# A change to a kernel

A Trainium2 kernel in Tile for eight cores. Each change is traced through the code before it is run; then its result is given, and at the end why.

## The inputs

From the reference program:

~~~python
D_MODEL = 2048
BATCH = 1
SEQ = 256
DEPTH = 1
CHUNK = 64
N_LEFT_CHUNKS = 8
BAND = (N_LEFT_CHUNKS + 1) * CHUNK
ATT_WIDTH = D_MODEL // 2
ATT_HEADS = 8
ATT_HEAD_DIM = ATT_WIDTH // ATT_HEADS
MAX_REL = 128
REL_SIZE = 2 * MAX_REL + 1
GRN_WIDTH = D_MODEL - ATT_WIDTH
GRN_HEADS = 8
GRN_KEY_DIM = GRN_WIDTH // GRN_HEADS
GRN_VAL_DIM = GRN_WIDTH // GRN_HEADS
MIX_WIDTH = ATT_WIDTH + GRN_WIDTH
IN_COLS = 3 * ATT_WIDTH + 4 * GRN_WIDTH
D_FF = -(-8 * D_MODEL // (3 * 256)) * 256
EPS = 1e-6
kernel_name = "hybrid_chunk_attn_hgrn2_block"
_drawn_inputs = setup_float32
def setup_float32(seed: int = 0) -> dict:
    key = jax.random.key(0)
    ks = jax.random.split(key, 16)
    f32 = jnp.float32
    x = jax.random.normal(ks[0], (BATCH, SEQ, D_MODEL), f32)
    norm1_gain = 1.0 + 0.02 * jax.random.normal(ks[1], (DEPTH, D_MODEL), f32)
    w_in = jax.random.normal(ks[2], (DEPTH, D_MODEL, IN_COLS), f32) * D_MODEL ** -0.5
    rel_bias = 0.1 * jax.random.normal(ks[3], (DEPTH, ATT_HEADS, REL_SIZE), f32)
    lower_bounds = 0.1 * jax.random.normal(ks[4], (DEPTH + 1, GRN_WIDTH), f32)
    grn_norm_gain = 1.0 + 0.02 * jax.random.normal(ks[5], (DEPTH, GRN_VAL_DIM), f32)
    attn_out_gain = 1.0 + 0.02 * jax.random.normal(ks[6], (DEPTH, ATT_WIDTH), f32)
    w_out = jax.random.normal(ks[7], (DEPTH, MIX_WIDTH, D_MODEL), f32) * MIX_WIDTH ** -0.5
    norm2_gain = 1.0 + 0.02 * jax.random.normal(ks[8], (DEPTH, D_MODEL), f32)
    w_gate = jax.random.normal(ks[9], (DEPTH, D_MODEL, D_FF), f32) * D_MODEL ** -0.5
    w_up = jax.random.normal(ks[10], (DEPTH, D_MODEL, D_FF), f32) * D_MODEL ** -0.5
    w_down = jax.random.normal(ks[11], (DEPTH, D_FF, D_MODEL), f32) * D_FF ** -0.5
    final_gain = 1.0 + 0.02 * jax.random.normal(ks[12], (D_MODEL,), f32)
    return {"x": x, "norm1_gain": norm1_gain, "w_in": w_in, "rel_bias": rel_bias,
            "lower_bounds": lower_bounds, "grn_norm_gain": grn_norm_gain,
            "attn_out_gain": attn_out_gain, "w_out": w_out, "norm2_gain": norm2_gain,
            "w_gate": w_gate, "w_up": w_up, "w_down": w_down, "final_gain": final_gain}
def setup_float32(seed=0):
    import zlib
    import numpy as np
    out = dict(_drawn_inputs(seed))
    spreads = {}
    factors = {'lower_bounds': 8.0,
     'grn_norm_gain': 6.814,
     'attn_out_gain': 4.566,
     'norm2_gain': 4.718,
     'final_gain': 2.903}
    for name, (base, spread) in spreads.items():
        noise = np.random.default_rng([zlib.crc32(name.encode()), seed]).standard_normal(out[name].shape)
        drawn = base * np.exp(spread * noise) if base else spread * noise
        out[name] = __import__('jax').numpy.asarray(drawn.astype(out[name].dtype))
    for name, factor in factors.items():
        out[name] = (out[name] * factor).astype(out[name].dtype)
    return out
def setup_inputs():
    return {k: jnp.asarray(v).astype(jnp.bfloat16) for k, v in setup_float32(0).items()}
~~~

## The kernel

This version passes the check below.

~~~python
import concourse.bass as bass
from concourse import mybir
BF = mybir.dt.bfloat16
F32 = mybir.dt.float32
U8 = mybir.dt.uint8
ACT = mybir.ActivationFunctionType
ALU = mybir.AluOpType
AXX = mybir.AxisListType.X
EPS = 1e-6
G8 = [list(range(8))]
A8 = ("core_a", "core_b", "hbm")
SCALE = 128 ** -0.5
def input_shard_spec():
    return {
        "rel_bias": (None, A8, None),
        "lower_bounds": (None, A8),
        "attn_out_gain": (None, A8),
        "w_out": (None, None, A8),
        "norm2_gain": (None, A8),
        "w_gate": (None, None, A8),
        "w_up": (None, None, A8),
        "w_down": (None, None, A8),
        "final_gain": (A8,),
    }
def kernel(tc, ins, outs):
    nc = tc.nc
    with tc.sbuf_pool(name="sb", bufs=1) as sb, tc.psum_pool(name="ps", bufs=8) as pp:
        _body(tc, nc, ins, outs, sb, pp)
def _body(tc, nc, ins, outs, sb, pp):
    def bank(dt=F32):
        return pp.tile([128, 512 if dt == F32 else 1024], dt, name="bank", tag="bank")
    def T(name, shape, dt=BF, tag=None):
        return sb.tile(shape, dt, name=name, **({"tag": tag} if tag else {}))
    V, A, P, PE, SP = nc.vector, nc.scalar, nc.gpsimd, nc.tensor, nc.sync
    A.preload_act_table_set("natural_log_exp_and_others")
    x = ins["x"][0]
    xs = T("xs", [128, 2, 2048])
    xsf = xs[:].rearrange("p h c -> p (h c)")
    xv = x.rearrange("(h p) c -> p h c", p=128)
    pid = SP.partition_id()
    par = pid % 2
    pr = pid // 2
    wv = ins["w_in"][0].rearrange("(k p) c -> p k c", p=128)
    winb = T("winb", [128, 3, 16, 256])
    win = [winb[:, r] for r in range(3)]
    wg_own = T("wgown", [128, 16, 128])
    tbase = [4096 - par * 1024, par * 1024, 5120 - par * 3072]
    qoff = [((pr + 3 - r) % 4) * 256 for r in range(3)]
    col = [SP.snap(tbase[r] + qoff[r]) for r in range(3)]
    gcol = SP.snap(pid * 128 + 6144)
    def load_win(r, k0, k1):
        SP.dma_start(out=win[r][:, k0:k1, :], in_=wv[:, k0:k1, bass.ds(col[r], 256)])
    for c in range(4):
        SP.dma_start(out=xs[:, :, c * 512:(c + 1) * 512], in_=xv[:, :, c * 512:(c + 1) * 512])
        load_win(0, 4 * c, 4 * c + 4)
    for r in (1, 2):
        for c in range(4):
            load_win(r, 4 * c, 4 * c + 4)
    xown_s = T("xown_s", [128, 2, 256])
    SP.dma_start(out=xown_s[:], in_=xv[:, :, bass.ds(SP.snap(pid * 256), 256)])
    for c in range(2):
        SP.dma_start(out=wg_own[:, 8 * c:8 * c + 8, :], in_=wv[:, 8 * c:8 * c + 8, bass.ds(gcol, 128)])
    wo = T("wo", [128, 16, 256])
    wov = ins["w_out"][0].rearrange("(k p) c -> p k c", p=128)
    for c in range(4):
        SP.dma_start(out=wo[:, 4 * c:4 * c + 4, :], in_=wov[:, 4 * c:4 * c + 4, :])
    wgu = T("wgu", [128, 16, 2, 704])
    gv = ins["w_gate"][0].rearrange("(k p) c -> p k c", p=128)
    uv = ins["w_up"][0].rearrange("(k p) c -> p k c", p=128)
    for c in range(8):
        SP.dma_start(out=wgu[:, 2 * c:2 * c + 2, 0, :], in_=gv[:, 2 * c:2 * c + 2, :])
        SP.dma_start(out=wgu[:, 2 * c:2 * c + 2, 1, :], in_=uv[:, 2 * c:2 * c + 2, :])
    wl = xsf[:, 0:2048].rearrange("p (k c) -> p k c", k=16)
    wd = winb[:].rearrange("p r k c -> p (r k c)").rearrange("p (r b c) -> p r b c", r=8, b=6)
    dv = ins["w_down"][0].rearrange("(r q) c -> r q c", q=704)
    g1 = T("g1", [128, 16])
    A.dma_start(out=g1[:], in_=ins["norm1_gain"][0].rearrange("(k p) -> p k", p=128))
    lbr = T("lbr", [128, 2])
    A.dma_start(out=lbr[:], in_=ins["lower_bounds"].rearrange("r p -> p r"))
    gn = T("gn", [128, 1])
    A.dma_start(out=gn[:], in_=ins["grn_norm_gain"].rearrange("o p -> p o"))
    ag = T("ag", [128, 1])
    A.dma_start(out=ag[:], in_=ins["attn_out_gain"].rearrange("o p -> p o"))
    g2 = T("g2", [128, 2])
    A.dma_start(out=g2[:], in_=ins["norm2_gain"][0].rearrange("(b p) -> p b", p=128))
    fg = T("fg", [128, 256])
    fgsrc = ins["final_gain"]
    A.dma_start(out=fg[:], in_=fgsrc[:].rearrange("(o c) -> o c", o=1).broadcast_to([128, 256]))
    rext = nc.dram_tensor("rext", [512], BF)
    rb = ins["rel_bias"][0]
    P.dma_start(out=rext[0:257].rearrange("(o c) -> o c", o=1), in_=rb[0:1, 0:257])
    P.dma_start(out=rext[257:512].rearrange("(c o) -> c o", o=1), in_=rb[0:1, 256:257].broadcast_to([255, 1]))
    hk = T("hk", [128, 2, 128])
    for b in range(2):
        src = rext[1 + 128 * b:1 + 128 * b + 128]
        hsrc = bass.AP(tensor=src.tensor, offset=src.offset, ap=[[1, 128], [1, 128]])
        P.dma_start(out=hk[:, b, :], in_=hsrc)
    identf = T("identf", [128, 128], F32)
    P.memset(identf[:], 0.0)
    P.affine_select(out=identf[:], in_=identf[:], compare_op=ALU.not_equal, fill=1.0, base=0,
                    pattern=[[-1, 128]], channel_multiplier=1)
    ident = T("ident", [128, 128])
    V.tensor_copy(ident[:], identf[:])
    anti = T("anti", [128, 128])
    P.memset(anti[:], 0.0)
    P.affine_select(out=anti[:], in_=anti[:], compare_op=ALU.not_equal, fill=128 ** 0.5, base=-127,
                    pattern=[[1, 128]], channel_multiplier=1)
    ones = T("ones", [128, 128])
    V.memset(ones[:], 1.0)
    ones8 = T("ones8", [8, 128], F32)
    V.memset(ones8[:], 1.0)
    mq = T("mq", [1, 128])
    V.memset(mq[:], 0.0)
    V.memset(mq[:, 0:64], 1.0)
    mk = T("mk", [1, 128])
    V.memset(mk[:], 0.0)
    V.memset(mk[:, 64:128], -1e30)
    cmf = T("cmf", [128, 128], F32)
    V.memset(cmf[:], 1.0)
    P.affine_select(out=cmf[:], in_=cmf[:], compare_op=ALU.is_ge, fill=0.0, base=0,
                    pattern=[[1, 128]], channel_multiplier=-1)
    cm = T("cm", [128, 128], U8)
    V.tensor_copy(cm[:], cmf[:])
    V.memset(cm[0:64, 64:128], 0)
    cmask = T("cmask", [128, 256], F32)
    V.memset(cmask[:], 1.0)
    for c in range(4):
        V.memset(cmask[:, 64 * c:64 * c + 1], 0.0)
    lbe = T("lbe", [128, 4], F32)
    V.tensor_tensor(lbe[:, 0:1], lbr[:, 1:2], lbr[:, 0:1], op=ALU.subtract)
    A.activation(lbe[:, 0:1], lbe[:, 0:1], ACT.Exp)
    V.tensor_scalar(lbe[:, 0:1], lbe[:, 0:1], 1.0, None, op0=ALU.add)
    V.reciprocal(lbe[:, 1:2], lbe[:, 0:1])
    V.tensor_scalar(lbe[:, 2:3], lbe[:, 1:2], -1.0, 1.0, op0=ALU.mult, op1=ALU.add)
    gnf = T("gnf", [128, 1], F32)
    V.tensor_copy(gnf[:], gn[:])
    agf = T("agf", [128, 1], F32)
    V.tensor_copy(agf[:], ag[:])
    epsb = T("epsb", [128, 1], F32)
    V.memset(epsb[:], EPS)
    def rsqrt_mean(out, in_, n, tmp):
        p = out.shape[0]
        A.activation(tmp, in_, ACT.Ln, bias=epsb[0:p, :], scale=1.0 / n)
        A.activation(out, tmp, ACT.Exp, scale=-0.5)
    xtb = T("xtb", [128, 2064], F32)
    xt = xtb[:, 0:2048].bitcast(BF).rearrange("p (k t) -> p k t", k=16)
    ss1 = T("ss1", [128, 2, 4], F32)
    junk = T("junk", [128, 512])
    for c in range(4):
        pt = bank(BF)
        ptv = pt[:].rearrange("p (k h t) -> p k h t", k=4, h=2)
        for k in range(4):
            for h in range(2):
                cc = (4 * c + k) * 128
                PE.transpose(ptv[:, k, h, :], xs[:, h, cc:cc + 128], ident[:])
        V.tensor_tensor(xt[:, 4 * c:4 * c + 4, :], pt[:].rearrange("p (k t) -> p k t", k=4),
                        g1[:, 4 * c:4 * c + 4].unsqueeze(2).broadcast_to([128, 4, 256]), op=ALU.mult)
        for h in range(2):
            A.activation(junk[:], xs[:, h, c * 512:(c + 1) * 512], ACT.Square, accum_out=ss1[:, h, c:c + 1])
    s1 = T("s1", [128, 2], F32)
    V.tensor_reduce(s1[:], ss1[:], axis=AXX, op=ALU.add)
    rs1 = T("rs1", [128, 2], F32)
    s1t = T("s1t", [128, 2], F32)
    rsqrt_mean(rs1[:], s1[:], 2048, s1t[:])
    rbp = bank()
    for h in range(2):
        PE.matmul(rbp[:, h * 128:(h + 1) * 128], lhsT=rs1[:, h:h + 1].broadcast_to([128, 128]),
                  rhs=identf[:], start=True, stop=True)
    rbc = T("rbc", [128, 256], F32)
    A.copy(rbc[:], rbp[:, 0:256])
    xo = T("xo", [128, 2, 2, 128], F32)
    vpid = V.partition_id()
    vpr = vpid // 2
    vq = [V.snap(((vpr + 3 - r) % 4) * 2) for r in range(3)]
    vp = [V.snap(((vpr + r + 1) % 4) * 2) for r in range(3)]
    sndb = T("sndb", [128, 3, 8, 256])
    rcvb = T("rcvb", [128, 3, 8, 256])
    snd = [sndb[:, r] for r in range(3)]
    rcv = [rcvb[:, r] for r in range(3)]
    loc = [T(f"loc{r}", [128, 2, 256]) for r in range(3)]
    for r in range(3):
        P.memset(snd[r], 0.0)
    mx = [T(f"mx{h}", [128, 2, 128]) for h in range(2)]
    mall = [T(f"mall{h}", [128, 8, 2, 128]) for h in range(2)]
    sa = [T(f"sa{h}", [1, 128], F32) for h in range(2)]
    saall = [T(f"saall{h}", [8, 128], F32) for h in range(2)]
    x2g = [T(f"x2g{h}", [128, 2, 128]) for h in range(2)]
    h2 = [T(f"h2{h}", [128, 8, 2, 128]) for h in range(2)]
    sx = [T(f"sx{h}", [1, 128], F32) for h in range(2)]
    sxall = [T(f"sxall{h}", [8, 128], F32) for h in range(2)]
    ff = [T(f"ff{h}", [128, 6, 128]) for h in range(2)]
    fall = [b[:].rearrange("p a b c -> p (a b c)")[:, 0:5120].rearrange("p (r b t) -> p r b t", r=8, b=5)
            for b in (sndb, rcvb)]
    fall5 = [wg_own[0:64, 8 * h:8 * h + 8, :] for h in range(2)]
    fin = [T(f"fin{h}", [128, 129], F32) for h in range(2)]
    finall = [xtb[:, 1032 * h:1032 * h + 1032].rearrange("p (r c) -> p r c", r=8) for h in range(2)]
    shared = [t[:] for t in [sndb, rcvb] + mall + saall + h2 + sxall + [wg_own, xtb]]
    with tc.collective(replica_groups=G8, shared_outs=shared, sems=17) as cc:
        sem = iter(cc.sems)
        def gather(dst, src, pattern="R p f -> S p R f", a2a=False):
            s = next(sem)
            kw = {"rearrange": pattern} if a2a else {"repeat": pattern}
            inc = cc.remote_dma_broadcast_einops(dst, src, remote_sem=s, **kw)
            cc.wait_inc(s, inc, acquire=[dst])
        for r in range(3):
            pj = bank()
            for b in range(2):
                for k in range(16):
                    PE.matmul(pj[:, b * 256:(b + 1) * 256], lhsT=win[r][:, k, b * 128:(b + 1) * 128],
                              rhs=xt[:, k, :], start=(k == 0), stop=(k == 15))
            V.tensor_tensor(snd[r][:, bass.ds(vq[r], 2), :], pj[:].rearrange("p (b t) -> p b t", b=2),
                            rbc[:].unsqueeze(1).broadcast_to([128, 2, 256]), op=ALU.mult)
            gather(rcv[r][:], snd[r][:], "R p S f -> S p R f", a2a=True)
        pxo = bank(BF)
        for h in range(2):
            for b in range(2):
                PE.transpose(pxo[:, (2 * h + b) * 128:(2 * h + b + 1) * 128],
                             xown_s[:, h, b * 128:(b + 1) * 128], ident[:])
        V.tensor_copy(xo[:].rearrange("p a b t -> p (a b t)"), pxo[:, 0:512])
        fq = T("fq", [128, 2, 256], F32)
        V.tensor_scalar(fq[:], rcv[0][:, bass.ds(vp[0], 2), :], -40.0, None, op0=ALU.max)
        def sigmoid(out, in_, tmp):
            A.activation(tmp, in_, ACT.Exp, scale=-1.0)
            A.activation(tmp, tmp, ACT.Ln, bias=1.0)
            A.activation(out, tmp, ACT.Exp, scale=-1.0)
        fs = T("fs", [128, 256], F32)
        tmp0 = T("tmp0", [128, 256], F32)
        sigmoid(fs[:], fq[:, 0, :], tmp0[:])
        ft = T("ft", [128, 256], F32)
        V.tensor_scalar(ft[:], fs[:], lbe[:, 2:3], lbe[:, 1:2], op0=ALU.mult, op1=ALU.add)
        kt = T("kt", [128, 256], F32)
        V.tensor_scalar(kt[:], ft[:], -1.0, 1.0, op0=ALU.mult, op1=ALU.add)
        lf = T("lf", [128, 256], F32)
        A.activation(lf[:], ft[:], ACT.Ln)
        bt = T("bt", [128, 256], F32)
        V.tensor_tensor_scan(bt[:], cmask[:], lf[:], 0.0, op0=ALU.mult, op1=ALU.add)
        qs = T("qs", [128, 256], F32)
        tmp1 = T("tmp1", [128, 256], F32)
        sigmoid(qs[:], fq[:, 1, :], tmp1[:])
        eb = T("eb", [128, 256], F32)
        A.activation(eb[:], bt[:], ACT.Exp)
        enb = T("enb", [128, 256], F32)
        A.activation(enb[:], bt[:], ACT.Exp, scale=-1.0)
        qf = T("qf", [128, 256], F32)
        V.tensor_tensor(qf[:], rcv[0][:, bass.ds(vp[0] + 1, 1), :].rearrange("p o t -> p (o t)"), qs[:], op=ALU.mult)
        qd = T("qd", [128, 256])
        V.tensor_tensor(qd[:], qf[:], eb[:], op=ALU.mult)
        kdf = T("kdf", [128, 256], F32)
        V.tensor_tensor(kdf[:], kt[:], enb[:], op=ALU.mult)
        kd = T("kd", [128, 256])
        A.copy(kd[:], kdf[:])
        kl = T("kl", [128, 256])
        ebl = eb[:].rearrange("p (c t) -> p c t", c=4)[:, :, 63:64]
        V.tensor_tensor(kl[:].rearrange("p (c t) -> p c t", c=4), kdf[:].rearrange("p (c t) -> p c t", c=4),
                        ebl.broadcast_to([128, 4, 64]), op=ALU.mult)
        klp = bank(BF)
        for h in range(2):
            PE.transpose(klp[:, h * 128:(h + 1) * 128], kl[:, h * 128:(h + 1) * 128], ident[:])
        klt = T("klt", [128, 2, 128])
        V.tensor_copy(klt[:].rearrange("p h k -> p (h k)"), klp[:, 0:256])
        at = T("at", [128, 2, 128])
        V.memset(at[:], 0.0)
        for h in range(2):
            ap_ = bank()
            PE.matmul(ap_[:, 0:128], lhsT=kd[:, h * 128:(h + 1) * 128], rhs=qd[:, h * 128:(h + 1) * 128],
                      start=True, stop=True)
            V.copy_predicated(at[:, h, :], cm[:], ap_[:, 0:128])
        V.tensor_copy(loc[1][:], rcv[1][:, bass.ds(vp[1], 2), :])
        qa, ka = loc[1][:, 0, :], loc[1][:, 1, :]
        pts = []
        for h in range(2):
            nk = 128 * (h + 1)
            sc = bank()
            for kb in range(h + 1):
                o = sc[:, kb * 128:(kb + 1) * 128]
                PE.matmul(o, lhsT=qa[:, h * 128:(h + 1) * 128], rhs=ka[:, kb * 128:(kb + 1) * 128],
                          start=True, stop=False)
                PE.matmul(o, lhsT=hk[:, h - kb, :], rhs=anti[:], start=False, stop=(kb != h))
                if kb == h:
                    PE.matmul(o, lhsT=mq[:], rhs=mk[:], start=False, stop=True)
            nm = T(f"nm{h}", [128, 1], F32)
            V.tensor_reduce(nm[:], sc[:, 0:nk], axis=AXX, op=ALU.max, negate=True)
            V.tensor_scalar(nm[:], nm[:], SCALE, None, op0=ALU.mult)
            pe_ = T(f"pe{h}", [128, nk], F32)
            rsum = T(f"rsum{h}", [128, 1], F32)
            A.activation(pe_[:], sc[:, 0:nk], ACT.Exp, bias=nm[:], scale=SCALE, accum_out=rsum[:])
            rinv = T(f"rinv{h}", [128, 1], F32)
            V.reciprocal(rinv[:], rsum[:])
            pb = T(f"pb{h}", [128, nk])
            V.tensor_scalar(pb[:], pe_[:], rinv[:], None, op0=ALU.mult)
            ptp = bank(BF)
            for kb in range(h + 1):
                PE.transpose(ptp[:, kb * 128:(kb + 1) * 128], pb[:, kb * 128:(kb + 1) * 128], ident[:])
            pt_ = T(f"pt{h}", [128, nk])
            A.copy(pt_[:], ptp[:, 0:nk])
            pts.append(pt_)
        gp = bank()
        for k in range(16):
            PE.matmul(gp[:, 0:256], lhsT=wg_own[:, k, :], rhs=xt[:, k, :], start=(k == 0), stop=(k == 15))
        gr = T("gr", [128, 256], F32)
        V.tensor_tensor(gr[:], gp[:, 0:256], rbc[:], op=ALU.mult)
        gc = T("gc", [128, 256], F32)
        V.tensor_scalar(gc[:], gr[:], -40.0, None, op0=ALU.max)
        gsg = T("gsg", [128, 256], F32)
        tmp2 = T("tmp2", [128, 256], F32)
        sigmoid(gsg[:], gc[:], tmp2[:])
        sg = T("sg", [128, 256], F32)
        V.scalar_tensor_tensor(sg[:], in0=gr[:], scalar=gnf[:], in1=gsg[:], op0=ALU.mult, op1=ALU.mult)
        for r in range(8):
            SP.dma_start(out=wd[:, r, 0:5, :], in_=dv[r, 0:640, :].rearrange("(b p) c -> p b c", p=128))
        SP.dma_start(out=wd[0:64, :, 5, :], in_=dv[:, 640:704, :].rearrange("r p c -> p r c"))
        V.tensor_copy(loc[2][:], rcv[2][:, bass.ds(vp[2], 2), :])
        vtp = bank(BF)
        for i in range(2):
            for h in range(2):
                PE.transpose(vtp[:, (2 * i + h) * 128:(2 * i + h + 1) * 128],
                             loc[2][:, i, h * 128:(h + 1) * 128], ident[:])
        vt = T("vt", [128, 2, 2, 128])
        V.tensor_copy(vt[:].rearrange("p a b c -> p (a b c)"), vtp[:, 0:512])
        vi, va = vt[:, 0], vt[:, 1]
        sts = [None]
        stf = None
        for c in range(3):
            up = bank()
            lo = 64 * (c % 2)
            PE.matmul(up[:, 0:128], lhsT=klt[lo:lo + 64, c // 2, :], rhs=vi[lo:lo + 64, c // 2, :],
                      start=True, stop=True)
            sb_ = T(f"stb{c}", [128, 128])
            if c == 0:
                nstf = T(f"stf{c}", [128, 128], F32)
                V.tensor_copy(nstf[:], up[:, 0:128])
            else:
                nstf = T(f"stf{c}", [128, 128], F32)
                V.scalar_tensor_tensor(nstf[:], in0=stf[:], scalar=eb[:, 64 * c + 63:64 * c + 64],
                                       in1=up[:, 0:128], op0=ALU.mult, op1=ALU.add)
            A.copy(sb_[:], nstf[:])
            stf = nstf
            sts.append(sb_)
        for h in range(2):
            oa = bank()
            for kb in range(h + 1):
                PE.matmul(oa[:, 0:128], lhsT=va[:, kb, :], rhs=pts[h][:, kb * 128:(kb + 1) * 128],
                          start=(kb == 0), stop=(kb == h))
            A.activation(mx[h][:, 0, :], oa[:, 0:128], ACT.Copy, scale=agf[:])
            sqa = T(f"sqa{h}", [128, 128])
            A.activation(sqa[:], oa[:, 0:128], ACT.Square)
            og = bank()
            PE.matmul(og[:, 0:128], lhsT=vi[:, h, :], rhs=at[:, h, :], start=True, stop=False)
            if h == 0:
                PE.matmul(og[:, 64:128], lhsT=sts[1][:], rhs=qd[:, 64:128], start=False, stop=True)
            else:
                PE.matmul(og[:, 0:64], lhsT=sts[2][:], rhs=qd[:, 128:192], start=False, stop=False)
                PE.matmul(og[:, 64:128], lhsT=sts[3][:], rhs=qd[:, 192:256], start=False, stop=True)
            sqo = T(f"sqo{h}", [128, 128])
            A.activation(sqo[:], og[:, 0:128], ACT.Square)
            sso = bank()
            PE.matmul(sso[:, 0:128], lhsT=ones[:], rhs=sqo[:], start=True, stop=True)
            osg = T(f"osg{h}", [128, 128], F32)
            V.tensor_tensor(osg[:], og[:, 0:128], sg[:, h * 128:(h + 1) * 128], op=ALU.mult)
            rso = T(f"rso{h}", [128, 128], F32)
            rst = T(f"rst{h}", [128, 128], F32)
            rsqrt_mean(rso[:], sso[:, 0:128], 128, rst[:])
            V.tensor_tensor(mx[h][:, 1, :], osg[:], rso[:], op=ALU.mult)
            gather(mall[h][:].rearrange("p r a t -> p r (a t)"), mx[h][:].rearrange("p a t -> p (a t)"))
            ssa = bank()
            PE.matmul(ssa[0:1, 0:128], lhsT=ones[:, 0:1], rhs=sqa[:], start=True, stop=True)
            V.tensor_copy(sa[h][:], ssa[0:1, 0:128])
            gather(saall[h][:], sa[h][:], "R p f -> S (R p) f")
        x2b = []
        for h in range(2):
            yo = bank()
            yv = yo[:].rearrange("p (s b t) -> p s b t", s=2, b=2)
            for s in (1, 0):
                for b in range(2):
                    for r in range(8):
                        PE.matmul(yv[:, s, b, :], lhsT=wo[:, 8 * s + r, b * 128:(b + 1) * 128],
                                  rhs=mall[h][:, r, s, :], start=(r == 0), stop=(r == 7))
            rp = bank()
            PE.matmul(rp[:, 0:128], lhsT=ones8[:], rhs=saall[h][:], start=True, stop=True)
            ra = T(f"ra{h}", [128, 128], F32)
            rat = T(f"rat{h}", [128, 128], F32)
            rsqrt_mean(ra[:], rp[:, 0:128], 1024, rat[:])
            rr = T(f"rr{h}", [128, 2, 128], F32, tag="rr")
            V.tensor_tensor(rr[:], yv[:, 1], xo[:, h], op=ALU.add)
            ta = T(f"ta{h}", [128, 2, 128], F32, tag="ta")
            V.tensor_tensor(ta[:], yv[:, 0], ra[:].unsqueeze(1).broadcast_to([128, 2, 128]), op=ALU.mult)
            x2 = T(f"x2{h}", [128, 2, 128])
            V.tensor_tensor(x2[:], ta[:], rr[:], op=ALU.add)
            V.tensor_tensor(x2g[h][:], x2[:], g2[:].unsqueeze(2).broadcast_to([128, 2, 128]), op=ALU.mult)
            gather(h2[h][:].rearrange("p r a t -> p r (a t)"), x2g[h][:].rearrange("p a t -> p (a t)"))
            sqx = T(f"sqx{h}", [128, 2, 128])
            A.activation(sqx[:], x2[:], ACT.Square)
            ssx = bank()
            for b in range(2):
                PE.matmul(ssx[0:1, 0:128], lhsT=ones[:, 0:1], rhs=sqx[:, b, :], start=(b == 0), stop=(b == 1))
            V.tensor_copy(sx[h][:], ssx[0:1, 0:128])
            gather(sxall[h][:], sx[h][:], "R p f -> S (R p) f")
            x2b.append(x2)
        r2s = []
        for h in range(2):
            rp = bank()
            PE.matmul(rp[:, 0:128], lhsT=ones8[:], rhs=sxall[h][:], start=True, stop=True)
            r2 = T(f"r2{h}", [128, 128], F32)
            r2t = T(f"r2t{h}", [128, 128], F32)
            rsqrt_mean(r2[:], rp[:, 0:128], 2048, r2t[:])
            r2s.append(r2)
        for h in range(2):
            r2 = r2s[h]
            bk = [bank(), bank(), bank()]
            def blk(i):
                return bk[i // 4][:, (i % 4) * 128:(i % 4 + 1) * 128]
            if h == 0:
                for c in range(8):
                    V.tensor_copy(wl[:, 2 * c:2 * c + 2, :].rearrange("p k (s f) -> p k s f", s=2),
                                  wgu[:, 2 * c:2 * c + 2, :, 640:704])
            for k in range(16):
                rhs = h2[h][:, k // 2, k % 2, :]
                lw = [wgu[:, k, 0, 128 * i:128 * i + 128] for i in range(4)]
                lw += [wgu[:, k, 1, 128 * i:128 * i + 128] for i in range(4)]
                lw += [wgu[:, k, 0, 512:640], wgu[:, k, 1, 512:640], wl[:, k, :]]
                for i in range(11):
                    PE.matmul(blk(i), lhsT=lw[i], rhs=rhs, start=(k == 0 and i % 4 == 0), stop=(k == 15), skip_group_check=True)
            for part, (n, gsl, usl, np_, f0) in enumerate((
                    (4, bk[0][:, 0:512], bk[1][:, 0:512], 128, 0),
                    (1, blk(8), blk(9), 128, 4),
                    (1, bk[2][0:64, 256:384], bk[2][64:128, 256:384], 64, 5))):
                rb_ = r2[0:np_, :].unsqueeze(1).broadcast_to([np_, n, 128])
                gs = xsf[0:np_, 2048:2048 + 256 * n].bitcast(F32).rearrange("p (n t) -> p n t", n=n)
                V.tensor_tensor(gs, gsl.rearrange("p (n t) -> p n t", n=n), rb_, op=ALU.mult)
                sl = T(f"sl{h}{part}", [np_, n, 128], F32, tag=f"sl{part}")
                A.activation(sl[:], gs, ACT.Silu)
                us = xsf[0:np_, 3072:3072 + 256 * n].bitcast(F32).rearrange("p (n t) -> p n t", n=n)
                V.tensor_tensor(us, usl.rearrange("p (n t) -> p n t", n=n), rb_, op=ALU.mult)
                V.tensor_tensor(ff[h][0:np_, f0:f0 + n, :], us, sl[:], op=ALU.mult)
            gather(fall[h][:].rearrange("p r a t -> p r (a t)"), ff[h][:, 0:5, :].rearrange("p a t -> p (a t)"))
            gather(fall5[h][:], ff[h][0:64, 5, :])
        for h in range(2):
            yd = bank()
            o = yd[:, 0:256]
            for b in range(2):
                PE.matmul(yd[:, b * 128:(b + 1) * 128], lhsT=x2b[h][:, b, :], rhs=ident[:], start=(b == 0), stop=False,
                          skip_group_check=True)
            for r in range(8):
                for b in range(5):
                    PE.matmul(o, lhsT=fall[h][:, r, b, :], rhs=wd[:, r, b, :], start=False, stop=False,
                              skip_group_check=True)
            for r in range(8):
                PE.matmul(o, lhsT=fall5[h][:, r, :], rhs=wd[0:64, r, 5, :], start=False, stop=(r == 7),
                          skip_group_check=True)
            jk = T(f"jk{h}", [128, 256], F32, tag="jk")
            A.activation(jk[:], o, ACT.Square, accum_out=fin[h][:, 128:129])
            V.tensor_tensor(fin[h][:, 0:128].bitcast(BF), o, fg[:], op=ALU.mult)
            gather(finall[h][:], fin[h][:])
            sf = T(f"sf{h}", [128, 1], F32)
            V.tensor_reduce(sf[:], finall[h][:, :, 128:129].rearrange("p r o -> p (r o)"),
                            axis=AXX, op=ALU.add)
            rf = T(f"rf{h}", [128, 1], F32)
            rft = T(f"rft{h}", [128, 1], F32)
            rsqrt_mean(rf[:], sf[:], 2048, rft[:])
            yo_ = xs[:, h, :].rearrange("p (r c) -> p r c", r=8)
            V.tensor_scalar(yo_, finall[h][:, :, 0:128].bitcast(BF), rf[:], None, op0=ALU.mult)
            SP.dma_start(out=outs[0][0, h * 128:(h + 1) * 128, :], in_=xs[:, h, :])
~~~

## The check

Each version is built for the chip and then run in the instruction-level simulator with its race detector on. The run must end, and the outputs must be finite and agree with the reference within bounds. A version can fail by a data race, a semaphore race, a deadlock, NaN or inf, wrong values, a read of memory that it has not written, or a refusal by the build. The simulator fills memory that was never written with NaN and refuses most reads of bytes that still belong to an earlier tile. Tile gives a tile its slot at its first write; tiles of one tag take their slots in the order in which the code first writes them, while other ready work may be reordered; a deadlock over slots is found when the kernel is built.

## Change 1, to the kernel above

~~~diff
--- before.py
+++ after.py
@@ -48,33 +48,43 @@
     qoff = [((pr + 3 - r) % 4) * 256 for r in range(3)]
     col = [SP.snap(tbase[r] + qoff[r]) for r in range(3)]
     gcol = SP.snap(pid * 128 + 6144)
-    def load_win(r, k0, k1):
-        SP.dma_start(out=win[r][:, k0:k1, :], in_=wv[:, k0:k1, bass.ds(col[r], 256)])
+    inflight = []
+    def load(out, in_, depth=4, after=()):
+        ins_ = SP.dma_start(out=out, in_=in_).ins
+        deps = list(after)
+        if len(inflight) >= depth:
+            deps.append(inflight[-depth])
+        for d in deps:
+            tc.add_manual_dep(ins_, d.name, mybir.DependencyInfo(mybir.DependencyClass.Sync,
+                                                                 mybir.DependencyReason.DATA), reason="load pacing")
+        inflight.append(ins_)
+        return ins_
+    def load_win(r, k0, k1, **kw):
+        load(win[r][:, k0:k1, :], wv[:, k0:k1, bass.ds(col[r], 256)], **kw)
     for c in range(4):
-        SP.dma_start(out=xs[:, :, c * 512:(c + 1) * 512], in_=xv[:, :, c * 512:(c + 1) * 512])
-        load_win(0, 4 * c, 4 * c + 4)
-    for r in (1, 2):
+        load(xs[:, :, c * 512:(c + 1) * 512], xv[:, :, c * 512:(c + 1) * 512], depth=8)
+    for r in range(3):
         for c in range(4):
             load_win(r, 4 * c, 4 * c + 4)
     xown_s = T("xown_s", [128, 2, 256])
-    SP.dma_start(out=xown_s[:], in_=xv[:, :, bass.ds(SP.snap(pid * 256), 256)])
-    for c in range(2):
-        SP.dma_start(out=wg_own[:, 8 * c:8 * c + 8, :], in_=wv[:, 8 * c:8 * c + 8, bass.ds(gcol, 128)])
+    load(xown_s[:], xv[:, :, bass.ds(SP.snap(pid * 256), 256)])
+    for c in range(4):
+        load(wg_own[:, 4 * c:4 * c + 4, :], wv[:, 4 * c:4 * c + 4, bass.ds(gcol, 128)])
     wo = T("wo", [128, 16, 256])
     wov = ins["w_out"][0].rearrange("(k p) c -> p k c", p=128)
-    for c in range(4):
-        SP.dma_start(out=wo[:, 4 * c:4 * c + 4, :], in_=wov[:, 4 * c:4 * c + 4, :])
+    for c in (2, 3, 0, 1):
+        load(wo[:, 4 * c:4 * c + 4, :], wov[:, 4 * c:4 * c + 4, :])
     wgu = T("wgu", [128, 16, 2, 704])
     gv = ins["w_gate"][0].rearrange("(k p) c -> p k c", p=128)
     uv = ins["w_up"][0].rearrange("(k p) c -> p k c", p=128)
     for c in range(8):
-        SP.dma_start(out=wgu[:, 2 * c:2 * c + 2, 0, :], in_=gv[:, 2 * c:2 * c + 2, :])
-        SP.dma_start(out=wgu[:, 2 * c:2 * c + 2, 1, :], in_=uv[:, 2 * c:2 * c + 2, :])
+        load(wgu[:, 2 * c:2 * c + 2, 0, :], gv[:, 2 * c:2 * c + 2, :])
+        load(wgu[:, 2 * c:2 * c + 2, 1, :], uv[:, 2 * c:2 * c + 2, :])
     wl = xsf[:, 0:2048].rearrange("p (k c) -> p k c", k=16)
     wd = winb[:].rearrange("p r k c -> p (r k c)").rearrange("p (r b c) -> p r b c", r=8, b=6)
     dv = ins["w_down"][0].rearrange("(r q) c -> r q c", q=704)
-    g1 = T("g1", [128, 16])
-    A.dma_start(out=g1[:], in_=ins["norm1_gain"][0].rearrange("(k p) -> p k", p=128))
+    g1r = T("g1r", [16, 128])
+    A.dma_start(out=g1r[:], in_=ins["norm1_gain"][0].rearrange("(k p) -> k p", p=128))
     lbr = T("lbr", [128, 2])
     A.dma_start(out=lbr[:], in_=ins["lower_bounds"].rearrange("r p -> p r"))
     gn = T("gn", [128, 1])
@@ -142,10 +152,13 @@
         p = out.shape[0]
         A.activation(tmp, in_, ACT.Ln, bias=epsb[0:p, :], scale=1.0 / n)
         A.activation(out, tmp, ACT.Exp, scale=-0.5)
-    xtb = T("xtb", [128, 2064], F32)
-    xt = xtb[:, 0:2048].bitcast(BF).rearrange("p (k t) -> p k t", k=16)
+    xt = T("xt", [128, 16, 256])
+    g1p = bank(BF)
+    PE.transpose(g1p[:, 0:16], g1r[:], ident[0:16, 0:16])
+    g1 = T("g1", [128, 16], F32)
+    V.tensor_copy(g1[:], g1p[:, 0:16])
     ss1 = T("ss1", [128, 2, 4], F32)
-    junk = T("junk", [128, 512])
+    junk = wgu[:, 15, 1, 0:512]
     for c in range(4):
         pt = bank(BF)
         ptv = pt[:].rearrange("p (k h t) -> p k h t", k=4, h=2)
@@ -156,30 +169,24 @@
         V.tensor_tensor(xt[:, 4 * c:4 * c + 4, :], pt[:].rearrange("p (k t) -> p k t", k=4),
                         g1[:, 4 * c:4 * c + 4].unsqueeze(2).broadcast_to([128, 4, 256]), op=ALU.mult)
         for h in range(2):
-            A.activation(junk[:], xs[:, h, c * 512:(c + 1) * 512], ACT.Square, accum_out=ss1[:, h, c:c + 1])
+            A.activation(junk, xs[:, h, c * 512:(c + 1) * 512], ACT.Square, accum_out=ss1[:, h, c:c + 1])
     s1 = T("s1", [128, 2], F32)
     V.tensor_reduce(s1[:], ss1[:], axis=AXX, op=ALU.add)
     rs1 = T("rs1", [128, 2], F32)
     s1t = T("s1t", [128, 2], F32)
     rsqrt_mean(rs1[:], s1[:], 2048, s1t[:])
-    rbp = bank()
-    for h in range(2):
-        PE.matmul(rbp[:, h * 128:(h + 1) * 128], lhsT=rs1[:, h:h + 1].broadcast_to([128, 128]),
-                  rhs=identf[:], start=True, stop=True)
-    rbc = T("rbc", [128, 256], F32)
-    A.copy(rbc[:], rbp[:, 0:256])
     xo = T("xo", [128, 2, 2, 128], F32)
     vpid = V.partition_id()
     vpr = vpid // 2
     vq = [V.snap(((vpr + 3 - r) % 4) * 2) for r in range(3)]
     vp = [V.snap(((vpr + r + 1) % 4) * 2) for r in range(3)]
     sndb = T("sndb", [128, 3, 8, 256])
-    rcvb = T("rcvb", [128, 3, 8, 256])
+    rcvb = T("rcvb", [128, 3072], F32)
     snd = [sndb[:, r] for r in range(3)]
-    rcv = [rcvb[:, r] for r in range(3)]
+    rcv = [rcvb[:, 1024 * r:1024 * r + 1024].bitcast(BF).rearrange("p (s t) -> p s t", s=8) for r in range(3)]
     loc = [T(f"loc{r}", [128, 2, 256]) for r in range(3)]
     for r in range(3):
-        P.memset(snd[r], 0.0)
+        (V, P, P)[r].memset(snd[r].rearrange("p s t -> p (s t)").bitcast(F32), 0.0)
     mx = [T(f"mx{h}", [128, 2, 128]) for h in range(2)]
     mall = [T(f"mall{h}", [128, 8, 2, 128]) for h in range(2)]
     sa = [T(f"sa{h}", [1, 128], F32) for h in range(2)]
@@ -188,13 +195,16 @@
     h2 = [T(f"h2{h}", [128, 8, 2, 128]) for h in range(2)]
     sx = [T(f"sx{h}", [1, 128], F32) for h in range(2)]
     sxall = [T(f"sxall{h}", [8, 128], F32) for h in range(2)]
-    ff = [T(f"ff{h}", [128, 6, 128]) for h in range(2)]
-    fall = [b[:].rearrange("p a b c -> p (a b c)")[:, 0:5120].rearrange("p (r b t) -> p r b t", r=8, b=5)
-            for b in (sndb, rcvb)]
-    fall5 = [wg_own[0:64, 8 * h:8 * h + 8, :] for h in range(2)]
+    sndf = sndb[:].rearrange("p r s t -> p (r s t)")
+    ff = [sndf[:, 768 * h:768 * h + 768].rearrange("p (n t) -> p n t", n=6) for h in range(2)]
+    gsb, slb, usb = [sndf[:, 1536 * i:1536 * i + 1536].bitcast(F32).rearrange("p (n t) -> p n t", n=6)
+                     for i in (1, 2, 3)]
+    fall = [T(f"fall{h}", [128, 8, 5, 128]) for h in range(2)]
+    fall5 = [mall[0][0:64, 4 * h:4 * h + 4].rearrange("p r s t -> p (r s t)").rearrange("p (r t) -> p r t", r=8)
+             for h in range(2)]
     fin = [T(f"fin{h}", [128, 129], F32) for h in range(2)]
-    finall = [xtb[:, 1032 * h:1032 * h + 1032].rearrange("p (r c) -> p r c", r=8) for h in range(2)]
-    shared = [t[:] for t in [sndb, rcvb] + mall + saall + h2 + sxall + [wg_own, xtb]]
+    finall = [rcvb[:, 1032 * h:1032 * h + 1032].rearrange("p (r c) -> p r c", r=8) for h in range(2)]
+    shared = [t[:] for t in [rcvb] + mall + saall + h2 + sxall + fall]
     with tc.collective(replica_groups=G8, shared_outs=shared, sems=17) as cc:
         sem = iter(cc.sems)
         def gather(dst, src, pattern="R p f -> S p R f", a2a=False):
@@ -208,9 +218,16 @@
                 for k in range(16):
                     PE.matmul(pj[:, b * 256:(b + 1) * 256], lhsT=win[r][:, k, b * 128:(b + 1) * 128],
                               rhs=xt[:, k, :], start=(k == 0), stop=(k == 15))
+            if r == 0:
+                rbp = bank()
+                for h in range(2):
+                    PE.matmul(rbp[:, h * 128:(h + 1) * 128], lhsT=rs1[:, h:h + 1].broadcast_to([128, 128]),
+                              rhs=identf[:], start=True, stop=True)
+                rbc = T("rbc", [128, 256], F32)
+                A.copy(rbc[:], rbp[:, 0:256])
             V.tensor_tensor(snd[r][:, bass.ds(vq[r], 2), :], pj[:].rearrange("p (b t) -> p b t", b=2),
                             rbc[:].unsqueeze(1).broadcast_to([128, 2, 256]), op=ALU.mult)
-            gather(rcv[r][:], snd[r][:], "R p S f -> S p R f", a2a=True)
+            gather(rcv[r], snd[r], "R p S f -> S p R f", a2a=True)
         pxo = bank(BF)
         for h in range(2):
             for b in range(2):
@@ -219,39 +236,37 @@
         V.tensor_copy(xo[:].rearrange("p a b t -> p (a b t)"), pxo[:, 0:512])
         fq = T("fq", [128, 2, 256], F32)
         V.tensor_scalar(fq[:], rcv[0][:, bass.ds(vp[0], 2), :], -40.0, None, op0=ALU.max)
-        def sigmoid(out, in_, tmp):
-            A.activation(tmp, in_, ACT.Exp, scale=-1.0)
-            A.activation(tmp, tmp, ACT.Ln, bias=1.0)
-            A.activation(out, tmp, ACT.Exp, scale=-1.0)
-        fs = T("fs", [128, 256], F32)
-        tmp0 = T("tmp0", [128, 256], F32)
-        sigmoid(fs[:], fq[:, 0, :], tmp0[:])
-        ft = T("ft", [128, 256], F32)
-        V.tensor_scalar(ft[:], fs[:], lbe[:, 2:3], lbe[:, 1:2], op0=ALU.mult, op1=ALU.add)
-        kt = T("kt", [128, 256], F32)
-        V.tensor_scalar(kt[:], ft[:], -1.0, 1.0, op0=ALU.mult, op1=ALU.add)
-        lf = T("lf", [128, 256], F32)
-        A.activation(lf[:], ft[:], ACT.Ln)
+        def sigmoid(out, in_):
+            A.activation(out, in_, ACT.Exp, scale=-1.0)
+            A.activation(out, out, ACT.Ln, bias=1.0)
+            A.activation(out, out, ACT.Exp, scale=-1.0)
+        fs = xsf[:, 0:512].bitcast(F32)
+        sigmoid(fs, fq[:, 0, :])
+        ft = xsf[:, 512:1024].bitcast(F32)
+        V.tensor_scalar(ft, fs, lbe[:, 2:3], lbe[:, 1:2], op0=ALU.mult, op1=ALU.add)
+        kt = xsf[:, 1024:1536].bitcast(F32)
+        V.tensor_scalar(kt, ft, -1.0, 1.0, op0=ALU.mult, op1=ALU.add)
+        lf = xsf[:, 1536:2048].bitcast(F32)
+        A.activation(lf, ft, ACT.Ln)
         bt = T("bt", [128, 256], F32)
-        V.tensor_tensor_scan(bt[:], cmask[:], lf[:], 0.0, op0=ALU.mult, op1=ALU.add)
-        qs = T("qs", [128, 256], F32)
-        tmp1 = T("tmp1", [128, 256], F32)
-        sigmoid(qs[:], fq[:, 1, :], tmp1[:])
+        V.tensor_tensor_scan(bt[:], cmask[:], lf, 0.0, op0=ALU.mult, op1=ALU.add)
+        qs = xsf[:, 2048:2560].bitcast(F32)
+        sigmoid(qs, fq[:, 1, :])
         eb = T("eb", [128, 256], F32)
         A.activation(eb[:], bt[:], ACT.Exp)
-        enb = T("enb", [128, 256], F32)
-        A.activation(enb[:], bt[:], ACT.Exp, scale=-1.0)
-        qf = T("qf", [128, 256], F32)
-        V.tensor_tensor(qf[:], rcv[0][:, bass.ds(vp[0] + 1, 1), :].rearrange("p o t -> p (o t)"), qs[:], op=ALU.mult)
+        enb = xsf[:, 2560:3072].bitcast(F32)
+        A.activation(enb, bt[:], ACT.Exp, scale=-1.0)
+        qf = xsf[:, 3072:3584].bitcast(F32)
+        V.tensor_tensor(qf, rcv[0][:, bass.ds(vp[0] + 1, 1), :].rearrange("p o t -> p (o t)"), qs, op=ALU.mult)
         qd = T("qd", [128, 256])
-        V.tensor_tensor(qd[:], qf[:], eb[:], op=ALU.mult)
-        kdf = T("kdf", [128, 256], F32)
-        V.tensor_tensor(kdf[:], kt[:], enb[:], op=ALU.mult)
+        V.tensor_tensor(qd[:], qf, eb[:], op=ALU.mult)
+        kdf = xsf[:, 3584:4096].bitcast(F32)
+        V.tensor_tensor(kdf, kt, enb, op=ALU.mult)
         kd = T("kd", [128, 256])
-        A.copy(kd[:], kdf[:])
+        A.copy(kd[:], kdf)
         kl = T("kl", [128, 256])
         ebl = eb[:].rearrange("p (c t) -> p c t", c=4)[:, :, 63:64]
-        V.tensor_tensor(kl[:].rearrange("p (c t) -> p c t", c=4), kdf[:].rearrange("p (c t) -> p c t", c=4),
+        V.tensor_tensor(kl[:].rearrange("p (c t) -> p c t", c=4), kdf.rearrange("p (c t) -> p c t", c=4),
                         ebl.broadcast_to([128, 4, 64]), op=ALU.mult)
         klp = bank(BF)
         for h in range(2):
@@ -267,7 +282,7 @@
             V.copy_predicated(at[:, h, :], cm[:], ap_[:, 0:128])
         V.tensor_copy(loc[1][:], rcv[1][:, bass.ds(vp[1], 2), :])
         qa, ka = loc[1][:, 0, :], loc[1][:, 1, :]
-        pts = []
+        pts, pbs = [], []
         for h in range(2):
             nk = 128 * (h + 1)
             sc = bank()
@@ -288,12 +303,7 @@
             V.reciprocal(rinv[:], rsum[:])
             pb = T(f"pb{h}", [128, nk])
             V.tensor_scalar(pb[:], pe_[:], rinv[:], None, op0=ALU.mult)
-            ptp = bank(BF)
-            for kb in range(h + 1):
-                PE.transpose(ptp[:, kb * 128:(kb + 1) * 128], pb[:, kb * 128:(kb + 1) * 128], ident[:])
-            pt_ = T(f"pt{h}", [128, nk])
-            A.copy(pt_[:], ptp[:, 0:nk])
-            pts.append(pt_)
+            pbs.append(pb)
         gp = bank()
         for k in range(16):
             PE.matmul(gp[:, 0:256], lhsT=wg_own[:, k, :], rhs=xt[:, k, :], start=(k == 0), stop=(k == 15))
@@ -302,13 +312,20 @@
         gc = T("gc", [128, 256], F32)
         V.tensor_scalar(gc[:], gr[:], -40.0, None, op0=ALU.max)
         gsg = T("gsg", [128, 256], F32)
-        tmp2 = T("tmp2", [128, 256], F32)
-        sigmoid(gsg[:], gc[:], tmp2[:])
+        sigmoid(gsg[:], gc[:])
         sg = T("sg", [128, 256], F32)
         V.scalar_tensor_tensor(sg[:], in0=gr[:], scalar=gnf[:], in1=gsg[:], op0=ALU.mult, op1=ALU.mult)
         for r in range(8):
             SP.dma_start(out=wd[:, r, 0:5, :], in_=dv[r, 0:640, :].rearrange("(b p) c -> p b c", p=128))
         SP.dma_start(out=wd[0:64, :, 5, :], in_=dv[:, 640:704, :].rearrange("r p c -> p r c"))
+        for h in range(2):
+            pb = pbs[h]
+            ptp = bank(BF)
+            for kb in range(h + 1):
+                PE.transpose(ptp[:, kb * 128:(kb + 1) * 128], pb[:, kb * 128:(kb + 1) * 128], ident[:])
+            pt_ = T(f"pt{h}", [128, nk])
+            A.copy(pt_[:], ptp[:, 0:nk])
+            pts.append(pt_)
         V.tensor_copy(loc[2][:], rcv[2][:, bass.ds(vp[2], 2), :])
         vtp = bank(BF)
         for i in range(2):
@@ -425,15 +442,13 @@
                     (1, blk(8), blk(9), 128, 4),
                     (1, bk[2][0:64, 256:384], bk[2][64:128, 256:384], 64, 5))):
                 rb_ = r2[0:np_, :].unsqueeze(1).broadcast_to([np_, n, 128])
-                gs = xsf[0:np_, 2048:2048 + 256 * n].bitcast(F32).rearrange("p (n t) -> p n t", n=n)
+                gs, sl, us = [t_[0:np_, f0:f0 + n, :] for t_ in (gsb, slb, usb)]
                 V.tensor_tensor(gs, gsl.rearrange("p (n t) -> p n t", n=n), rb_, op=ALU.mult)
-                sl = T(f"sl{h}{part}", [np_, n, 128], F32, tag=f"sl{part}")
-                A.activation(sl[:], gs, ACT.Silu)
-                us = xsf[0:np_, 3072:3072 + 256 * n].bitcast(F32).rearrange("p (n t) -> p n t", n=n)
+                A.activation(sl, gs, ACT.Silu)
                 V.tensor_tensor(us, usl.rearrange("p (n t) -> p n t", n=n), rb_, op=ALU.mult)
-                V.tensor_tensor(ff[h][0:np_, f0:f0 + n, :], us, sl[:], op=ALU.mult)
+                V.tensor_tensor(ff[h][0:np_, f0:f0 + n, :], us, sl, op=ALU.mult)
             gather(fall[h][:].rearrange("p r a t -> p r (a t)"), ff[h][:, 0:5, :].rearrange("p a t -> p (a t)"))
-            gather(fall5[h][:], ff[h][0:64, 5, :])
+            gather(fall5[h], ff[h][0:64, 5, :])
         for h in range(2):
             yd = bank()
             o = yd[:, 0:256]
@@ -450,7 +465,7 @@
             jk = T(f"jk{h}", [128, 256], F32, tag="jk")
             A.activation(jk[:], o, ACT.Square, accum_out=fin[h][:, 128:129])
             V.tensor_tensor(fin[h][:, 0:128].bitcast(BF), o, fg[:], op=ALU.mult)
-            gather(finall[h][:], fin[h][:])
+            gather(finall[h], fin[h][:])
             sf = T(f"sf{h}", [128, 1], F32)
             V.tensor_reduce(sf[:], finall[h][:, :, 128:129].rearrange("p r o -> p (r o)"),
                             axis=AXX, op=ALU.add)
~~~

### Trace

1. The diff, in order.
 - SP loads go through `load`, which adds Sync edges to earlier loads. `wg_own` takes four pieces and `wo` goes 2, 3, 0, 1.
 - `g1` becomes a row load `g1r` [16, 128], a PE transpose into a bank, and an F32 copy.
 - `xt` becomes its own tile. `junk` becomes `wgu[:, 15, 1, 0:512]`.
 - `rbp`/`rbc` move into the r = 0 trip.
 - `rcvb` becomes F32 [128, 3072] with bf16 views. The `snd` memsets become F32 and are split between V and P.
 - `ff`, `gsb`, `slb`, `usb` move into `sndb`. `fall` gets its own tiles, `fall5` moves into `mall[0]`, and `finall` into `rcvb`.
 - The gate temporaries move into `xs`. The sigmoids run in place.
 - The `ptp` loop moves below the `wd` loads.

2. Pacing: can the new edges form a cycle? The list `inflight` only holds earlier instructions, and `deps.append(inflight[-depth])` points backwards. The x loads use depth 8 with 0 to 3 entries, so they get no edge. Load 4 (win[0], c = 0) depends on load 0, and the last wgu load depends on the load four before it. All are SP DMAs in program order, so the graph is acyclic.

3. `g1r`: the transpose of [16, 128] with `ident[0:16, 0:16]` gives [128, 16] in a BF bank, two-byte elements, even count and unit step. The copy reads `g1p[:, 0:16]`, exactly what was written. `ident` is written earlier. Legal.

4. `junk`: who else uses wgu[:, 15, 1, 0:512]? The c = 7 trip `load(wgu[:, 2 * c:2 * c + 2, 1, :], uv[...])` writes k = 14, 15 of that plane, and it stands before the eight statements `A.activation(junk, ..., ACT.Square, ...)`. Tile keeps write-after-write in code order, so the squares land after the up weights. No later load writes them again. The FFN reads `wgu[:, k, 1, 128 * i:128 * i + 128]` for i = 0..3; at k = 15 these 512 columns hold squares of x near 1 rather than weights of size about 2048 ** -0.5 = 0.022. One of sixteen contraction blocks of four up-projection blocks is therefore wrong, on every schedule. The values stay finite, so this is a wrong-value fault if the run reaches the outputs.

5. `rbc` in the loop: it is written at r = 0 before the first `V.tensor_tensor(snd[r]...)`, and is used at r = 1, 2 and by `gr`. `rs1` is computed before the collective. Closed.

6. `rcvb` views: 1024 F32 columns are 2048 bf16 = 8 × 256, three of which fill 3072. `finall` takes F32 columns 0:1032 and 1032:2064, which are rcv[0], rcv[1] and a strip of rcv[2]. Could a peer's `fin` land before a core has read its `rcv`? A peer sends `fin` only after receiving `ff` from every core, and each core's `ff` follows its `h2`, its `mx` and so its reads of `rcv[0]`, `rcv[1]` and `rcv[2]` (`loc[2]` feeds `vt`, then `mx`). The gathers carry the order.

7. `fall5` in `mall[0]`: partitions 0:64, rows 4h..4h+3, 4 × 256 = 1024 = 8 × 128 elements. Remote writes overwrite `mall[0]`. Every core's `ff[0]` needs `h2[0]` from all cores, and each `x2g[0]` follows that core's `yv` matmuls over `mall[0]`. Ordered.

8. `sndb` reuse: `ff` takes 0:768 and 768:1536, and the three scratch views start at 1536, 3072 and 4608, ending at 6144 = 3 × 8 × 256. They are disjoint. The a2a sources are whole `snd[r]`, memset before. Part trips use f0 = 0, 4, 5 with n = 4, 1, 1; `ff[h][0:64, 5]` is written before it is sent, and rows 64:128 of it are not read. Closed.

9. `xs` scratch: eight disjoint 512-column pieces up to 4096. The transposes and squares that read `xs` come earlier in code; `wl` and the output rewrites come later, and Tile orders accesses to one tile. In-place activations read and write the same addresses one for one.

10. Space in bytes per partition. The six large weight and input tiles: 8192 + 24576 + 4096 + 1024 + 8192 + 45056 = 91136. Constants, gains and first statistics are about 5696, giving 96832. `xt` 8192, `xo` 2048, `sndb` and `rcvb` 24576, `loc` 3072, `mx` 1024, `mall` 8192, `sa`/`saall` 2048, `x2g` 1024, `h2` 8192, `sx`/`sxall` 2048, `fall` 20480, `fin` 1088 reach 178816. `rbc` through `sg`, with attention tiles, add 15296: 194112. `vt`, states, squares, `osg`/`rso`/`rst` add 7424: 201536. `ra` to `sqx` add 6144, `r2`/`r2t` 2048, `jk` and the final scalars 1216: 210944. The Trainium skill's SBUF page gives about 208 KiB = 212992 usable. It fits by about 2 KiB.

11. Moved `ptp` loop: which value has `nk`? The line `nk = 128 * (h + 1)` stays in the first loop, whose last trip leaves 256. The second loop sets only `pb = pbs[h]`. At h = 0, `for kb in range(h + 1)` makes one transpose, into `ptp[:, 0:128]`. Then `pt_ = T(f"pt{h}", [128, nk])` is [128, 256] and `A.copy(pt_[:], ptp[:, 0:nk])` reads columns 0:256. Columns 128:256, bytes 256:512 of the bank, have no writer under this tile. At h = 1 two transposes cover 0:256, so that trip is sound.

12. What is in those bytes? Bank tiles in code order: `g1p`, four `pt`, `pj`, `rbp`, `pj`, `pj`, `pxo`, `klp`, two `ap_`, two `sc`, `gp`: 16, so this `ptp` is the 17th and with `bufs=8` its slot is reused. The bytes belong to an earlier tile, or were never written if that tile left them alone. Either way the ScalarE read is refused. The attention matmul at h = 0 uses only `pts[0][:, 0:128]`, so the surplus would not reach the output, but the read itself happens.

13. Remaining: `V` and `P` F32 memsets of whole `snd` slices are aligned (4096 bytes each). The `wo` reordering covers all 16 k. Both close.

14. Two faults are certain on every schedule. The h = 0 copy reads 128 unwritten columns of a recycled PSUM bank during attention; the clobbered up weights only show in the FFN and the outputs. The read comes first. Forecast: the simulator stops at `A.copy(pt_[:], ptp[:, 0:nk])` for h = 0; past that, the values would be wrong.

Verdict before the run: it reads memory that it has not written, or goes out of bounds (chance of passing: 2 in 100).

### Result

The version read memory that it had not written, or went out of bounds.

~~~text
concourse.bass_interp.WorkerFailure: Worker process crashed during simulation: 1 (exit code 1), 2 (exit code 1), 3 (exit code 1), 5 (exit code 1), 6 (exit code 1), 7 (exit code 1), 8 (exit code 1)
Worker 1 raised RuntimeError: Attempt to read data for psum tensor bank_530 (id: 17) accessed memory that's potentially conflicting with
- bank_384 (line 31, id: 9)
(The other workers' errors are in this exception's `raised`, and on stderr.)
~~~

## Trying a fix

Steps 11 and 12 found it: `bank_530` (id 17) is the 17th bank, the h = 0 `ptp`, and `bank_384` (id 9) is likely the r = 2 `pj`. The moved loop must set its own `nk`. Step 4's `junk` needs a place overwritten later: `xo`.

~~~diff
--- before.py
+++ after.py
@@ -159,5 +159,6 @@
     V.tensor_copy(g1[:], g1p[:, 0:16])
     ss1 = T("ss1", [128, 2, 4], F32)
-    junk = wgu[:, 15, 1, 0:512]
+    xo = T("xo", [128, 2, 2, 128], F32)
+    junk = xo[:].rearrange("p a b t -> p (a b t)")[:, 0:256].bitcast(BF)
     for c in range(4):
         pt = bank(BF)
@@ -176,5 +177,4 @@
     s1t = T("s1t", [128, 2], F32)
     rsqrt_mean(rs1[:], s1[:], 2048, s1t[:])
-    xo = T("xo", [128, 2, 2, 128], F32)
     vpid = V.partition_id()
     vpr = vpid // 2
@@ -321,4 +321,5 @@
         for h in range(2):
             pb = pbs[h]
+            nk = 128 * (h + 1)
             ptp = bank(BF)
             for kb in range(h + 1):
~~~

At h = 0 the copy now reads 128 columns, all written by its one transpose. The squares write 256 F32 columns of `xo`, which the later `pxo` copy overwrites whole before any read, so the up weights stay intact. No tile is added and `pt0` shrinks, so space does not grow. The remaining risk is a cross-core order of the reused `rcvb`, `mall[0]` or `sndb` that the early stop hid; steps 6, 7 and 8 argue against it. Chance of passing: 87 in 100.

The patched version passed the check.

The run confirms that the two repairs (`nk` set again in the moved loop, and `junk` placed in `xo`) together clear the refused read and leave values within bounds; neither repair was run alone, and the patched version was not run on a chip. The patch cures both faults. It gives up only the placement of `junk` in `wgu`; the new order it brings is that the `pxo` copy into `xo` follows the eight squares. The reuse of `rcvb`, `mall[0]` and `sndb`, named as a risk, raised no report.

## Why change 1 failed

The rule comes from the check: most reads of bytes that still belong to an earlier tile are refused, and this ScalarE copy was such a read. A copy out of a reused bank may cover only what this tile's own writes have covered. Before the change the transposes stood in the loop that set `nk`, so the size copied matched the number of transposes on each trip.

The second fault has its own rule: Tile keeps the code order of two writes to the same bytes, so scratch written after the load over loaded data that is still to be read destroys that data. Before the change `junk` was a tile of its own. In `xo` the squares come first and the real values later.

On a chip the copy would return stale PSUM data into `pt_` columns 128:256, which the h = 0 matmul never reads (`kb` is only 0). By the code this read alone harms nothing there; not run.

The trace in hindsight. Steps 11 and 12 decided it. The result settles that the bytes belonged to an earlier tile; they were not unwritten. Step 4's second fault, the squares over loaded up weights, is real in the code but was masked by the earlier stop, so its effect was not run.

To carry over. When a loop body is split in two, list each variable that the first half sets on each trip and the second half reads, and check that the second half sets it again on each trip; a leftover size such as `nk` can make a copy read more of a PSUM tile than that trip wrote.
